# A change to a kernel

A Trainium2 kernel in raw Bass. Each change is traced through the code before it is run; then its result is given, and at the end why.

## The inputs

From the reference program:

~~~python
D_MODEL = 1024
BATCH = 1
SEQ = 512
DEPTH = 2
CHUNK = 64
RMS_EPS = 1e-6
SSM_GROUP = 16
SSM_WIDTH = D_MODEL // 4
SSM_GROUPS = SSM_WIDTH // SSM_GROUP
SSM_STATE = 64
GMLP_HEADS = 4
GMLP_HEAD_DIM = 64
GMLP_WIDTH = GMLP_HEADS * GMLP_HEAD_DIM
GMLP_BLOCK = 128
ATT_HEADS = 8
ATT_HEAD_DIM = 64
ATT_WIDTH = ATT_HEADS * ATT_HEAD_DIM
KV_RANK = 128
IDX_HEADS = 4
IDX_DIM = 64
TOPK_MAX = 256
Q_BLOCK = 128
MIX_WIDTH = SSM_WIDTH + GMLP_WIDTH + ATT_WIDTH
IN_SIZES = (SSM_WIDTH, GMLP_WIDTH, GMLP_WIDTH, ATT_WIDTH, KV_RANK, IDX_HEADS * IDX_DIM, IDX_DIM, IDX_HEADS)
IN_WIDTH = sum(IN_SIZES)
IN_SPLITS = [sum(IN_SIZES[:i + 1]) for i in range(len(IN_SIZES) - 1)]
PEER_HEADS = 8
PEER_KEY_DIM = 128
PEER_N_KEYS = 128
PEER_N_EXPERTS = PEER_N_KEYS * PEER_N_KEYS
PEER_TOPK = 16
PEER_TOKEN_BLOCK = 128
kernel_name = "hybrid_s5_gmlp_dsa_peer_adaln"
~~~

The reference program's inputs, by name, type and shape:

~~~text
x: float32 [1, 512, 1024]
c: float32 [1, 1024]
norm1_g: float32 [2, 1024]
norm2_g: float32 [2, 1024]
w_mod: float32 [2, 1024, 6144]
b_mod: float32 [2, 6144]
w_in: float32 [2, 1024, 1732]
ssm_a_re_log: float32 [2, 16, 64]
ssm_a_im: float32 [2, 16, 64]
ssm_b_re: float32 [2, 16, 64, 16]
ssm_b_im: float32 [2, 16, 64, 16]
ssm_c_re: float32 [2, 16, 16, 64]
ssm_c_im: float32 [2, 16, 16, 64]
ssm_d: float32 [2, 256]
ssm_log_dt: float32 [2, 16]
ssm_w_glu: float32 [2, 256, 256]
ssm_b_glu: float32 [2, 256]
gmlp_w_sp: float32 [2, 4, 128, 128]
gmlp_b_sp: float32 [2, 4, 128]
kv_norm_g: float32 [2, 128]
w_uk: float32 [2, 8, 64, 128]
w_uv: float32 [2, 8, 128, 64]
w_out: float32 [2, 1024, 1024]
peer_w_q: float32 [2, 1024, 1024]
peer_k1: float32 [2, 128, 64]
peer_k2: float32 [2, 128, 64]
peer_u: float32 [2, 16384, 1024]
peer_v: float32 [2, 16384, 1024]
final_g: float32 [1024]
~~~

## The kernel

This version passes the check below. Parts that the changes do not touch are left out, as marked.

~~~python
import math
from contextlib import ExitStack
import numpy as np
import concourse.bass as bass
from concourse import mybir
F32 = mybir.dt.float32
I32 = mybir.dt.int32
U32 = mybir.dt.uint32
ALU = mybir.AluOpType
ACT = mybir.ActivationFunctionType
AXX = mybir.AxisListType.X
D = 1024
T = 128
SEQ = 512
NB = SEQ // T
DEPTH = 2
KT = D // 128
EPS = 1e-6
IN_W = 1732
# ... lines 20 to 25 left out
PAR_W, RAW_W = 2820, 288
NC = 4 * 16 + 12 * 4
NR = 8
NSTEP = T // 4
HS, HE = NSTEP // 2, HK // 2
NWM = 4
WML = 31 + 33 * 16
MOD_EARLY = 4
# ... lines 34 to 37 left out
C_V, C_Q, C_CKV, C_QI, C_KI, C_WI = 512, 768, 1280, 1408, 1664, 1728
GROUPS = [(0, 512), (512, 512), (1024, 512), (1536, IN_W - 1536)]
SHIFT1, SCALE1, GATE1, SHIFT2, SCALE2, GATE2 = range(6)
# ... lines 41 to 58 stand in the diff
    n = (DOTS_FIRST if is_first(b) else DOTS)[stage]
    return n if i is None else n[i]
def mix_by(b, stage, i=None):
    n = (MIX_FIRST if is_first(b) else MIX)[stage]
    return n if i is None else n[i]
NAMES = """x_in idx_moved bsp_in ss1 h_ready hT_ps hT_sb proj_ps proj_sb ki_cached bu_ps bu_used prods y_ps glu_in glu_th
yg_ready z_ps z_th vn_ready ckvn_ready g_ps mix_ready ckvT_ps ckv_cached sc_ps relu_sb qa_ps qa_sb
# ... lines 66 to 72 stand in the diff
        def sb(name, cols, dt=F32, rows=128):
            return ctx.enter_context(nc.sbuf_tensor(name, [rows, cols], dt))
        def ps(name, cols):
            return ctx.enter_context(nc.psum_tensor(name, [128, cols], F32))
        ringU = [sb(f"ringU{i}", D) for i in range(NR)]
        ringV = [sb(f"ringV{i}", D) for i in range(NR)]
        wm = [sb(f"wm{i}", WML) for i in range(2)]
        wring = [sb(f"wring{i}", KT * 512) for i in range(2)]
        modb = sb("modb", 6 * D)
        wk = sb("wk", 4 * D)
        xs, hh, hT = sb("xs", D), sb("hh", D), sb("hT", D)
        mixT = sb("mixT", D)
        pr = sb("pr", 3 * 512 + 260)
        h2g, g2g = sb("h2g", D), sb("g2g", D)
        cosT, sinT = sb("cosT", D), sb("sinT", D)
        BBre, BBim = sb("BBre", 256), sb("BBim", 256)
        nCre, crep = sb("nCre", 256), sb("crep", KT * 32)
# ... lines 90 to 97 left out
        sums = sb("sums", 128)
        ones = sums[0:1, :]
# ... lines 100 to 108 left out
        raw, c_in = wk[:, 0:RAW_W], wk[:, 280:288]
        iota16 = sb("iota16", 16)
        cols = sb("cols", 64)
        it = sb("it", 16, I32)
        state = sb("state", 16)
        py = ps("py", D)
# ... lines 115 to 120 stand in the diff
        def col(i, n=1):
            return cols[:, i:i + n]
        SS1, RS1, SS2, RS2, B128, LIMP, PCOL, HALF = range(8)
        V5, R5, MU, DEN, NM, RD, WSC, CACT = 9, 14, 19, 23, 31, 39, 47, 55
        S = {n: ctx.enter_context(nc.semaphore(n)) for n in NAMES}
        nums = sorted(s.num for s in S.values())
# ... lines 127 to 137 left out
        def legs(eng, leg):
            for n in range(2 * NB + 2):
                l, b = divmod(n, NB)
                mixers = n < 2 * NB
                leg(min(l, 1), b if mixers else None, mixers, LANDU * (n - 1) if 1 <= n <= 2 * NB else None,
                    divmod(n - 2, NB) if n >= 2 else None, n)
        def tiles(n):
            return (HE if n == 1 else 0), LANDV * (n - 1) - LANDV // 2
        def parameter_loads(eng, l):
            eng.dma_start(par[:, :], A["par"][l]).then_inc(S["par_in"], 16)
            eng.dma_start(hh[:, :], A["norm1_g"][l].partition_broadcast(128),
# ... lines 149 to 151 left out
        def _(pool):
            pool.memset(ident[:, :], 0.0).then_inc(consts, 1)
            pool.memset(sums[:, :], 0.0).then_inc(consts, 1)
# ... lines 155 to 165 left out
            for p in range(0, 128, 32):
                pool.wait_ge(consts, 11 + p // 32)
                pool.memset(sums[p:p + 1, :], 1.0).then_inc(consts, 1)
# ... lines 169 to 216 left out
        def _(a):
            a.wait_ge(consts, 19)
            def leg(l, b, mixers, u, v_, g):
# ... lines 220 to 238 left out
                def squashed(half):
                    a.wait_ge(S["act_pre"], half + 1)
                    a.activation(wts[:, half * HE:(half + 1) * HE], wts[:, half * HE:(half + 1) * HE], ACT.Tanh,
                                 scale=GELU_S).then_inc(S["act_th"], 1)
                def turned(half, src):
                    a.wait_ge(S["wT_ps"], half + 1)
                    a.activation(wT[half][:, :], src, ACT.Copy).then_inc(S["wT_sb"], 1)
                    a.wait_ge(S["wT_sb"], half + 1)
                    if half == 0:
                        most[0] = NSTEP // NWM
                def copy(dst, src, sem):
                    a.activation(dst, src, ACT.Copy).then_inc(S[sem], 1)
                def modulation(n0, n1):
                    for m in range(n0, n1, 2):
                        for n in (m, m + 1):
                            a.wait_ge(S["part_ps"], 4 * (n + 1))
                            copy(hT[:, (n % 2) * 512:(n % 2 + 1) * 512], pw[:, (n % 2) * 512:(n % 2 + 1) * 512], "part_sb")
                        for n in (m, m + 1):
# ... lines 257 to 265 stand in the diff
                    a.wait_ge(S["x_in"], 16)
                    a.activation(pr[:, 512:1536], xs[:, :], ACT.Square, accum_out=col(SS1)).then_inc(S["ss1"], 1)
                    columns(mix_by(b, "start"))
                    for n in range(2):
                        a.wait_ge(S["hT_ps"], n + 1)
                        copy(hT[:, n * 512:(n + 1) * 512], pj[n][:, :], "hT_sb")
                    for n in range(4):
                        a.wait_ge(S["proj_ps"], n + 1)
                        wide = 512 if n < 3 else 260
                        copy(pr[:, n * 512:n * 512 + wide], pj[n % 2][:, 0:wide], "proj_sb")
# ... lines 276 to 283 stand in the diff
                    columns(mix_by(b, "states"))
# ... lines 285 to 291 stand in the diff
                    columns(mix_by(b, "gated"))
                    a.wait_ge(S["z_ps"], 1)
# ... lines 294 to 300 stand in the diff
                        a.wait_ge(S["sc_ps"], h + 1)
                        a.activation(wk[:, 2048 + h * 512:2048 + h * 512 + W], pw[:, h * 512:h * 512 + W],
                                     ACT.Relu).then_inc(S["relu_sb"], 1)
                    for n in range(2):
                        a.wait_ge(S["qa_ps"], n + 1)
                        for i in range(4):
                            a.activation(hh[:, n * 512 + i * 128:n * 512 + (i + 1) * 128], pj[n][:, i * 128:(i + 1) * 128], ACT.Copy,
                                         scale=AHD ** -0.5 / SLOPES[2 * i + n]).then_inc(S["qa_sb"], 1)
                    columns(mix_by(b, "picked"))
                    def evac_p(h):
# ... lines 311 to 313 left out
                        copy(hT[:, (h % 2) * 512:(h % 2) * 512 + W], pj[h % 2][:, 0:W], "pt_sb")
                        if h in (3, 7):
# ... lines 316 to 318 left out
                            copy(pr[:, (h // 4) * 512:(h // 4 + 1) * 512], pw[:, 1024:1536], "o_sb")
                    for h in range(AH):
# ... lines 321 to 328 left out
                        if u is not None and h == turnover(b) + 2:
                            turned(0, pw[:, 1536:1664])
                        columns(mix_by(b, "heads", h))
# ... lines 332 to 335 left out
                    copy(mixT[:, 512:1024], pw[:, 1536:2048], "yc_sb")
                    columns(mix_by(b, "values"))
                    a.wait_ge(S["x1_ready"], 2)
# ... lines 339 to 344 stand in the diff
                    columns(mix_by(b, "queries", 0))
                    for n in range(2):
                        a.wait_ge(S["pq_ps"], n + 1)
                        copy(pr[:, n * 512:(n + 1) * 512], pj[n][:, :], "pq_sb")
                        if n == 0:
# ... lines 350 to 357 stand in the diff
                    if u is not None:
                        squashed(0)
                        turned(0, pw[:, 1536:1664])
                if u is not None:
# ... lines 362 to 364 left out
                    turned(1, pj[1][:, 0:128])
# ... lines 366 to 368 left out
        def _(t):
            t.wait_ge(consts, 15)
            def leg(l, b, mixers, u, v_, g):
# ... lines 372 to 374 left out
                def mix(n):
                    if v_ is None and u is None:
                        return
                    while done[0] < min(n, NSTEP if u is not None else HS):
# ... lines 379 to 386 left out
                        for c in range(2):
                            for j in range(4):
                                at = 31 + 33 * (NWM * j + i) - m % HS
                                mm = t.matmul(py[32 * j:32 * j + 32, c * 512:(c + 1) * 512], wm[e % 2][:, at:at + 32],
                                              ringV[(4 * m + j) % NR][:, c * 512:(c + 1) * 512],
                                              start=m == HS, stop=m == HS - 1)
                                if c == 1:
                                    mm.then_inc(S["mixed"], 1)
                        done[0] += 1
                def weights_turned(dst, half):
                    t.wait_ge(S["w_ready"], half + 1)
                    for lo in (0, 64):
                        mm = t.matmul(dst[lo:lo + 64, :], wts[:, half * HE:(half + 1) * HE], ident[:, :], start=True, stop=True)
                    mm.then_inc(S["wT_ps"], 1)
                def turn(dst, src, last=None):
                    m = t.transpose(dst, src, ident[:, :])
                    if last:
                        m.then_inc(S[last], 1)
                wn = [0]
# ... lines 406 to 412 stand in the diff
                    return wring[n % 2]
                def modulation(m):
                    for n in (m, m + 1):
                        wt = weights()
                        if n >= 2:
                            t.wait_ge(S["part_sb"], n - 1)
                        at = (n % 2) * 512
                        for k in range(KT):
                            j = k % 4
                            mm = t.matmul(pw[32 * j:32 * j + 32, at:at + 512], crep[:, k * 32:(k + 1) * 32],
                                          wt[:, k * 512:(k + 1) * 512], start=k < 4, stop=k >= 4)
                            if k >= 4:
                                mm.then_inc(S["part_ps"], 1)
                    for n in (m, m + 1):
                        t.wait_ge(S["part_sb"], n + 1)
                        if n >= 2:
                            t.wait_ge(S["mod_sb"], n - 1)
                        at = 1024 + (n % 2) * 512
                        t.matmul(pw[:, at:at + 512], sums[:, :], hT[:, (n % 2) * 512:(n % 2 + 1) * 512], start=True, stop=False)
# ... lines 432 to 441 stand in the diff
                            modulation(m)
                    mix(mix_by(b, "start"))
                    t.wait_ge(S["h_ready"], 1)
                    for k in range(KT):
                        turn(pj[k // 4][:, (k % 4) * 128:(k % 4 + 1) * 128], hh[:, k * 128:(k + 1) * 128],
                             "hT_ps" if k % 4 == 3 else None)
                    t.wait_ge(S["hT_sb"], 2)
                    def across(dst, wt, gc, c0, width, last=None):
                        for k in range(KT):
                            mm = t.matmul(dst, wt[:, k * gc + c0:k * gc + c0 + width], hT[:, k * 128:(k + 1) * 128],
                                          start=k == 0, stop=k == KT - 1)
                        return mm
                    def along(dst, wt, gc, c0, width):
                        for k in range(KT):
                            mm = t.matmul(dst, hT[:, k * 128:(k + 1) * 128], wt[:, k * gc + c0:k * gc + c0 + width],
                                          start=k == 0, stop=k == KT - 1)
                        return mm
                    wt = weights()
                    for f in range(4):
                        mm = across(pj[0][:, f * 128:(f + 1) * 128], wt, 512, f * 128, 128)
                    mm.then_inc(S["proj_ps"], 1)
                    mix(mix_by(b, "projected", 0))
                    wt = weights()
                    along(pj[1][:, 0:256], wt, 512, 0, 256)
                    for f in range(2):
                        mm = across(pj[1][:, 256 + f * 128:384 + f * 128], wt, 512, 256 + f * 128, 128)
                    mm.then_inc(S["proj_ps"], 1)
                    def injected():
                        t.wait_ge(S["proj_sb"], 1)
                        for ri, BB in enumerate((BBre, BBim)):
                            for j in range(2):
                                for q in range(4):
                                    mm = t.matmul(pw[:, q * 512 + ri * 256 + j * 128:q * 512 + ri * 256 + (j + 1) * 128],
                                                  BB[32 * q:32 * q + 32, j * 128:(j + 1) * 128],
                                                  pr[32 * q:32 * q + 32, j * 128:(j + 1) * 128], start=True, stop=True)
                        mm.then_inc(S["bu_ps"], 1)
                    if not is_first(b):
# ... lines 479 to 481 left out
                    mix(mix_by(b, "projected", 1))
                    wt = weights()
                    for f in range(2):
                        across(pj[0][:, f * 128:(f + 1) * 128], wt, 512, f * 128, 128)
                    along(pj[0][:, 256:384], wt, 512, 256, 128)
                    across(pj[0][:, 384:512], wt, 512, 384, 128).then_inc(S["proj_ps"], 1)
                    mix(mix_by(b, "projected", 2))
                    wt = weights()
                    gc = GROUPS[3][1]
                    t.wait_ge(S["proj_sb"], 2)
                    across(pj[1][:, 0:128], wt, gc, 0, 128)
                    across(pj[1][0:64, 128:256], wt, gc, 128, 64)
                    across(pj[1][64:128, 128:256], wt, gc, 128, 64)
                    along(pj[1][:, 256:260], wt, gc, 192, 4).then_inc(S["proj_ps"], 1)
# ... lines 496 to 502 stand in the diff
                        t.wait_ge(S["bb_in"], 2)
# ... lines 504 to 510 stand in the diff
                        for q in range(4):
                            m = q * 2 + j
                            dst = pj[0][32 * q:32 * q + 32, j * 128:(j + 1) * 128]
                            cs = slice(j * 128 + 32 * q, j * 128 + 32 * q + 32)
# ... lines 515 to 521 stand in the diff
                    t.wait_ge(S["bsp_in"], 16)
                    t.wait_ge(S["ki_cached"], 1)
                    for h in range(4):
                        dst = pj[1][64 * (h % 2):64 * (h % 2) + 64, (h // 2) * 128:(h // 2 + 1) * 128]
                        t.matmul(dst, wk[:, 1024 + h * 64:1088 + h * 64], wsT[:, h * 128:(h + 1) * 128], start=True, stop=False)
                        mm = t.matmul(dst, ones[0:1, 0:64], bsp[0:1, h * 128:(h + 1) * 128], start=False, stop=True)
                    mm.then_inc(S["g_ps"], 1)
# ... lines 529 to 535 stand in the diff
                    for jo in range(2):
                        for ji in range(2):
                            mm = t.matmul(pj[0][:, 256 + jo * 128:384 + jo * 128],
# ... lines 539 to 545 stand in the diff
                    W = seen(b)
                    for h in range(IH if b > 0 else 0):
                        lo = 64 * (h % 2)
                        at = 1408 if h < 2 else 1536
                        t.matmul(pw[:, h * 512:h * 512 + W], pr[lo:lo + 64, at:at + 128], kiT_all[lo:lo + 64, 0:W],
# ... lines 551 to 553 left out
                    for n in range(2):
                        for i in range(4):
                            at = 768 + i * 128 if i < 2 else 1024 + (i - 2) * 128
                            mm = t.matmul(pj[n][:, i * 128:(i + 1) * 128], wuk[64 * n:64 * n + 64, i * 128:(i + 1) * 128],
                                          pr[64 * n:64 * n + 64, at:at + 128], start=True, stop=True)
                        mm.then_inc(S["qa_ps"], 1)
                    mix(mix_by(b, "picked"))
# ... lines 561 to 563 left out
                    def logits(h):
# ... lines 565 to 567 left out
                        t.matmul(pw[:, (h % 2) * 512:(h % 2) * 512 + W], q, ckvT_all[:, 0:W],
                                 start=True, stop=True).then_inc(S["lg_ps"], 1)
                    def values(h):
# ... lines 571 to 579 left out
                        for s in range(b + 1):
                            mm = t.matmul(pw[:, 1024 + (h % 4) * 128:1152 + (h % 4) * 128], ckv_all[:, s * 128:(s + 1) * 128],
                                          hT[:, (h % 2) * 512 + s * 128:(h % 2) * 512 + (s + 1) * 128], start=s == 0, stop=s == b)
                        mm.then_inc(S["o_ps"], 1)
                    logits(0)
                    for h in range(AH):
                        if h + 1 < AH:
                            logits(h + 1)
                        if h >= 1:
                            values(h - 1)
                        if u is not None and h == turnover(b) + 2:
                            weights_turned(pw[:, 1536:1664], 0)
                        mix(mix_by(b, "heads", h))
                    values(AH - 1)
# ... lines 594 to 596 left out
                    for h in range(AH):
                        mm = t.matmul(pw[64 * (h % 2):64 * (h % 2) + 64, 1536 + (h // 2) * 128:1664 + (h // 2) * 128],
                                      wuv[:, h * 64:(h + 1) * 64], pr[:, h * 128:(h + 1) * 128], start=True, stop=True)
                    mm.then_inc(S["yc_ps"], 1)
                    mix(mix_by(b, "values"))
                    t.wait_ge(S["yc_sb"], 1)
                    for n in range(2):
                        wt = weights()
                        for k in range(KT):
                            mm = t.matmul(pj[n][:, :], mixT[:, k * 128:(k + 1) * 128], wt[:, k * 512:(k + 1) * 512],
# ... lines 607 to 612 stand in the diff
                             "h2T_ps" if k % 4 == 3 else None)
                    mix(mix_by(b, "h2"))
                    t.wait_ge(S["h2T_sb"], 2)
                    for n in range(2):
                        wt = weights()
                        for f in range(4):
                            mm = across(pj[n][:, f * 128:(f + 1) * 128], wt, 512, f * 128, 128)
                        mm.then_inc(S["pq_ps"], 1)
                        mix(mix_by(b, "queries", n))
                    t.wait_ge(S["pq_sb"], 2)
                    for half in range(2):
                        for f in range(PH):
                            mm = t.matmul(pw[:, (half * 8 + f) * 128:(half * 8 + f + 1) * 128], pr[64 * half:64 * half + 64, f * 128:(f + 1) * 128],
# ... lines 626 to 631 stand in the diff
                        weights_turned(pw[:, 1536:1664], 0)
                mix(NSTEP)
                if mixers:
                    t.wait_ge(S["routed"], 1)
                    for half in range(2):
                        for lo in (0, 64):
                            t.matmul(pj[0][lo:lo + 64, half * 128:(half + 1) * 128], hT[:, 512 + half * HE:512 + (half + 1) * HE],
                                     ident[:, :], start=True, stop=True)
                if u is not None:
                    weights_turned(pj[1][:, 0:128], 1)
# ... lines 642 to 644 left out
        def _(v):
# ... lines 646 to 652 left out
            def leg(l, b, mixers, u, v_, g):
                done, chained = [0], [0]
                def link(ins):
                    chained[0] += 1
                    ins.then_inc(S["chain"], 1)
                    v.wait_ge(S["chain"], chained[0])
# ... lines 659 to 673 left out
                def activate(half):
                    hs = slice(half * HE, (half + 1) * HE)
                    v.wait_ge(S["dots"], (half + 1) * HE)
# ... lines 677 to 679 left out
                def weigh(half):
                    hs = slice(half * HE, (half + 1) * HE)
                    v.wait_ge(S["act_th"], half + 1)
# ... lines 683 to 685 left out
                def finished():
# ... lines 687 to 689 left out
                    if v_[0] < DEPTH - 1:
                        v.tensor_tensor(xn, xn, py[:, :], ALU.add).then_inc(S["xn_ready"], 1)
# ... lines 692 to 698 left out
                def final_gain():
                    if v_ is not None and v_[0] == DEPTH - 1:
                        v.wait_ge(S["gain_in"], 16)
                        v.scalar_tensor_tensor(xn, xn, col(RS1), wk[:, 2 * D:3 * D], ALU.mult, ALU.mult).then_inc(S["xo_ready"], 1)
                        v.wait_ge(S["xo_ready"], 1)
                def rsqrt(dst, src, bits):
                    tmp = bits.bitcast(F32)
                    link(v.tensor_scalar(bits, src.bitcast(I32), 1, None, ALU.logical_shift_right))
                    link(v.tensor_scalar(dst.bitcast(I32), bits, -1.0, float(0x5f3759df), ALU.mult, ALU.add))
                    for _ in range(3):
                        link(v.scalar_tensor_tensor(tmp, dst, -0.5, dst, ALU.mult, ALU.mult))
                        link(v.tensor_tensor(tmp, tmp, src, ALU.mult))
                        link(v.scalar_tensor_tensor(dst, tmp, 1.5, dst, ALU.add, ALU.mult))
                def sm8(i):
                    return sm[:, i * 8:(i + 1) * 8]
                def exp8(dst, x, lo, hi):
# ... lines 715 to 724 left out
                        link(v.tensor_scalar(p, p, c, None, ALU.add))
                    link(v.tensor_scalar(n, n, 127.0, None, ALU.add))
                    link(v.tensor_copy(q.bitcast(I32), n))
# ... lines 728 to 740 stand in the diff
                    dt, lre, mag = sm8(3), sm8(4), sm8(5)
                    exp8(dt, ldt, -87.0, 88.0)
                    exp8(lre, are, -87.0, 88.0)
# ... lines 744 to 746 left out
                    gathered(dots_by(b, "prepared", 2))
# ... lines 748 to 786 left out
                def parameters(mag, lre, aim, cr, ci, t1, t2):
# ... lines 788 to 845 left out
                    gathered(dots_by(b, "prepared", 9))
# ... lines 847 to 856 left out
                    v.tensor_copy(BBre[:, :], pw[:, 0:256]).then_inc(S["bb_in"], 1)
                    v.tensor_copy(BBim[:, :], pw[:, 256:512]).then_inc(S["bb_in"], 1)
                def gained(i, gain, count):
                    v.scalar_tensor_tensor(mod(i), mod(i), 1.0, gain, ALU.add, ALU.mult).then_inc(S["gained"], 1)
                    v.wait_ge(S["gained"], count)
                def mod(i, c0=0, n=D):
                    return modb[:, i * D + c0:i * D + c0 + n]
                def normed(ss, rs, scale, shift, ready):
                    link(v.tensor_scalar(col(ss), col(ss), 1.0 / D, EPS, ALU.mult, ALU.add))
                    rsqrt(col(rs), col(ss), it[:, 2:3])
                    link(v.scalar_tensor_tensor(hh[:, :], xs[:, :], col(rs), mod(scale), ALU.mult, ALU.mult))
# ... lines 868 to 875 stand in the diff
                        link(v.tensor_scalar(col(B128), col(B128), 128.0, None, ALU.add))
                        link(v.tensor_scalar(col(LIMP), col(LIMP), 128.0, None, ALU.add))
                    gathered(dots_by(b, "start"))
# ... lines 879 to 885 stand in the diff
                    bre, bim = pq[:, :, 0, :], pq[:, :, 1, :]
                    def q4(x):
                        return x.rearrange("p (q x) -> p q x", q=4)
                    t1, t2, t3, t4 = (wk[:, i * D:(i + 1) * D] for i in range(4))
# ... lines 890 to 898 left out
                    gathered(dots_by(b, "projected", 2))
                    for m in range(8):
                        ms = slice(m * 128, (m + 1) * 128)
                        mg = m8[:, m:m + 1].broadcast_to([128, 128])
# ... lines 903 to 905 left out
                    gathered(dots_by(b, "projected", 3))
# ... lines 907 to 913 left out
                    v.tensor_tensor(state[:, 0:8], last(t1), last(t3), ALU.subtract).then_inc(S["state_re"], 1)
# ... lines 915 to 937 left out
                    v.tensor_tensor(mixT[:, 256:512], pj[1][:, 0:256], pr[:, 256:512], ALU.mult).then_inc(S["mix_ready"], 1)
# ... lines 939 to 961 left out
                    if b == 0:
                        link(v.tensor_tensor(D_, am, nd, ALU.add))
                        gathered(dots_by(b, "picked", TOPK // 8 - 1))
                    else:
# ... lines 966 to 973 left out
                        gathered(dots_by(b, "scored"))
                        for r in range(TOPK // 8):
                            link(v.max(top8[:, :], sc))
                            link(v.match_replace(sc, top8[:, :], sc, GONE))
                            gathered(dots_by(b, "picked", r))
# ... lines 979 to 985 stand in the diff
                        v.wait_ge(S["exp_done"], h + 1)
                        link(v.reciprocal(col(RD + h), col(DEN + h)))
                        P = wk[:, 3072 + (h % 2) * 512:3072 + (h % 2) * 512 + W]
                        v.tensor_scalar(P, P, col(RD + h), None, ALU.mult).then_inc(S["p_ready"], 1)
                    for h in range(AH):
# ... lines 991 to 994 left out
                        v.tensor_tensor_reduce(out=L, in0=D_, in1=pw[:, (h % 2) * 512:(h % 2) * 512 + W], scale=-SLOPES[h],
# ... lines 996 to 1003 left out
                        gathered(dots_by(b, "heads", h))
# ... lines 1005 to 1007 left out
                    gathered(dots_by(b, "values"))
                    final_gain()
                    for n in range(2):
                        v.wait_ge(S["out_ps"], n + 1)
                        ns = slice(n * 512, (n + 1) * 512)
# ... lines 1013 to 1070 left out
                    v.tensor_tensor(gw8, cv8, cv8[:, :, 0:1].broadcast_to([128, 8, 16]), ALU.subtract).then_inc(S["top_ready"], 1)
# ... lines 1072 to 1085 left out
                    if v_ is not None:
                        v.wait_ge(S["x_out"], 16)
# ... lines 1088 to 1103 left out
                    v.tensor_tensor(gw8, gw8, cols[:, V5:V5 + 8].unsqueeze(2).broadcast_to([128, 8, 16]), ALU.mult).then_inc(S["routed"], 1)
# ... lines 1105 to 1128 left out
                if mixers:
# ... lines 1130 to 1132 left out
                    if b == 1:
                        note(v.tensor_copy(g2g[:, :], mod(GATE2)))
                meet(v, "dve")
            legs(v, leg)
        @block.sync
        def _(sp):
            sp.wait_ge(consts, 19)
# ... lines 1140 to 1151 stand in the diff
                    if n >= 2:
                        sem, count = users[n - 2]
                        sp.wait_ge(S[sem], count)
                    sp.dma_start(wring[n % 2][:, 0:KT * width].rearrange("p (k c) -> p k c", k=KT),
                                 src.rearrange("(k p) c -> p k c", p=128)[:, :, c0:c0 + width]).then_inc(S[f"w_l{n % 2}"], 16)
                def passed():
# ... lines 1158 to 1161 left out
                    if mixers:
                        sp.wait_ge(S["nmax"], 1)
                    sp.dma_start(wk[:, D:2 * D], x_mix[rows, :]).then_inc(S["x1_loaded"], 16)
                    if gl == DEPTH - 1:
                        if mixers:
                            sp.wait_ge(S["exp_done"], AH)
                        sp.dma_start(wk[:, 2 * D:3 * D], bcast(A["final_g"])).then_inc(S["gain_in"], 16)
                        sp.wait_ge(S["xo_ready"], 1)
                        sp.dma_start(out.rearrange("o s d -> (o s) d")[rows, :], wk[:, D:2 * D]).then_inc(S["x_out"], 16)
                    else:
                        sp.wait_ge(S["xn_ready"], 1)
                        sp.dma_start(x_mid[rows, :], wk[:, D:2 * D]).then_inc(S["x_out"], 16)
# ... lines 1174 to 1201 stand in the diff
                    sp.wait_ge(S["x_out"], 16)
# ... lines 1203 to 1209 stand in the diff
                for s in go.values():
                    sp.sem_inc(s, 1)
            legs(sp, leg)
_INS = ["x", "norm1_g", "norm2_g", "w_mod", "b_mod", "w_in", "gmlp_b_sp", "w_out", "peer_w_q", "peer_u", "peer_v", "final_g"]
# ... lines 1214 to 1241 left out
def kernel(**inputs):
# ... lines 1243 to 1245 left out
    arrays, A = {}, {}
    host = {name: np.ascontiguousarray(inputs[name]) for name in _INS}
    host.update(laid_out(inputs))
    for name, a in host.items():
        arrays[f"in_{name}"] = a
        A[name] = nc.dram_tensor(f"in_{name}", a.shape, mybir.dt.from_np(a.dtype), kind="ExternalInput").ap()
# ... lines 1252 to 1255 left out
~~~

## The check

Each version is built for the chip and then run in the instruction-level simulator with its race detector on. The run must end, and the outputs must be finite and agree with the reference within bounds. A version can fail by a data race, a semaphore race, a deadlock, NaN or inf, wrong values, a read of memory that it has not written, or a refusal by the build. The simulator fills memory that was never written with NaN and refuses most reads of bytes that still belong to an earlier tile.

## Change 1, to the kernel above

~~~diff
--- before.py
+++ after.py
@@ -41,18 +41,20 @@
 DOTS = {"start": 5, "projected": [0, 14, 18, 21], "states": 30, "gated": 34, "scored": 38,
         "picked": [38 + (r + 1) * 10 // 16 for r in range(16)], "heads": [48 + (h + 1) * 26 // 8 for h in range(8)],
         "values": 82, "x1": 83, "queries": 95, "routing": [101, 107, 113, 117, 120, 122, 124]}
-DOTS_FIRST = {"prepared": [1, 2, 5, 9, 12, 16, 20, 24, 28, 31], "start": 14, "projected": [0, 36, 40, 44],
-              "states": 52, "gated": 56, "scored": 58, "picked": [60] * 16,
-              "heads": [60 + (h + 1) * 24 // 8 for h in range(8)], "values": 90, "x1": 91, "queries": 103,
-              "routing": [108, 113, 117, 120, 122, 124, 126]}
+DOTS_FIRST = {"prepared": [3, 4, 7, 10, 13, 16, 19, 22, 25, 28], "start": 2, "projected": [0, 30, 34, 38],
+              "states": 44, "gated": 48, "scored": 54, "picked": [56] * 16,
+              "heads": [56 + (h + 1) * 26 // 8 for h in range(8)], "values": 88, "x1": 89, "queries": 101,
+              "routing": [106, 111, 116, 119, 121, 123, 125]}
 MIX = {"start": 1, "projected": [2, 3, 4, 5], "states": 6, "gated": 7, "picked": 11,
        "heads": [12, 13, 14, 15, 16, 16, 16, 18], "values": 19, "x1": 20, "h2": 21, "queries": [22, 23], "routing": 28}
-MIX_FIRST = dict(MIX, mod=[0, 1, 1, 2, 9, 10, 11, 11, 12, 13, 14, 14], start=3, projected=[4, 6, 7, 8], states=10, gated=12,
-                 picked=15, heads=[15, 16, 16, 16, 18, 19, 19, 20], values=21, x1=22, h2=23, queries=[24, 25], routing=29)
+MIX_FIRST = dict(MIX, mod=[0] * 12, start=1, projected=[2, 4, 5, 7], states=10, gated=12,
+                 picked=14, heads=[14, 15, 16, 16, 16, 17, 18, 19], values=20, x1=21, h2=22, queries=[23, 24], routing=28)
 def is_first(b):
     return b == 0
 def turnover(b):
-    return 1 if is_first(b) else 4
+    return 2 if is_first(b) else 4
+def is_fresh(l, b):
+    return l == 0 and b == 0
 def seen(b):
     return (b + 1) * T
 def dots_by(b, stage, i=None):
@@ -66,7 +68,7 @@
 lg_ps nmax exp_done p_ready pt_ps pt_sb o_ps o_sb yc_ps yc_sb out_ps x1_ready ss2 h2_ready
 h2T_ps h2T_sb pq_ps pq_sb s_ps top_ready gexp routed chain act_pre act_th w_ready wT_ps wT_sb wm_ready dots
 mixed xn_ready x1_loaded x1_saved cc_exp crep_ready e_ready e_ps mod_ps mod_sb gained b_loaded params par_in gain1_in gain2_in part_ps part_sb bb_in w_l0 w_l1
-gain_in state_re xo_ready x_out""".split()
+gain_in state_re xo_ready x_out late_ps late_sb nmod_ps nmod_sb nmod_out0 nmod_out1 late_b mod_in mod_in2""".split()
 def build(nc, A, out):
     ctx = ExitStack()
     with ctx:
@@ -115,6 +117,7 @@
         pj = [ps("pj0", 512), ps("pj1", 512)]
         pw = ps("pw", 4 * 512)
         x_mid = nc.dram_tensor("x_mid", [SEQ, D], F32, kind="Internal").ap()
+        mod_next = nc.dram_tensor("mod_next", [128, 6 * D], F32, kind="Internal").ap()
         x_mix = nc.dram_tensor("x_mix", [SEQ, D], F32, kind="Internal").ap()
         ux = A["peer_u"].rearrange("l e d -> (l e) d")
         vx = A["peer_v"].rearrange("l e d -> (l e) d")
@@ -257,9 +260,21 @@
                             a.wait_ge(S["mod_ps"], n + 1)
                             copy(modb[:, n * 512:(n + 1) * 512], pw[:, 1024 + (n % 2) * 512:1536 + (n % 2) * 512], "mod_sb")
                             columns(mix_by(b, "mod", n))
+                def later(m):
+                    for n in (m, m + 1):
+                        half = slice((n % 2) * 512, (n % 2 + 1) * 512)
+                        a.wait_ge(S["late_ps"], 4 * (n + 1))
+                        copy(ringV[6][:, half], py[:, half], "late_sb")
+                    for n in (m, m + 1):
+                        half = slice((n % 2) * 512, (n % 2 + 1) * 512)
+                        a.wait_ge(S["nmod_ps"], n + 1)
+                        if n >= 2:
+                            a.wait_ge(S[f"nmod_out{n % 2}"], 16 * (n // 2))
+                        copy(ringV[7][:, half], pw[:, half] if m == 0 else pj[n % 2][:, :], "nmod_sb")
                 if mixers:
                     if is_first(b):
                         parameter_loads(a, l)
+                    if is_fresh(l, b):
                         a.wait_ge(S["params"], 16)
                         a.activation(cols[:, CACT:CACT + 8], c_in, ACT.Exp, scale=-1.0).then_inc(S["cc_exp"], 1)
                         modulation(0, MOD_EARLY)
@@ -276,8 +291,9 @@
                         if n < 3:
                             columns(mix_by(b, "projected", n))
                     copy(kiT_all[:, bass.ds(b * T, T)], pj[1][:, 128:256], "ki_cached")
+                    if is_fresh(l, b):
+                        modulation(4, 8)
                     if is_first(b):
-                        modulation(4, 8)
                         a.wait_ge(S["y_ps"], 1)
                         a.dma_start(wk[:, 3 * D:4 * D], A["norm2_g"][l].partition_broadcast(128),
                                     allow_slow_non_contiguous=True).then_inc(S["gain2_in"], 16)
@@ -285,7 +301,7 @@
                     a.wait_ge(S["ckvT_ps"], 1)
                     copy(ckvT_all[:, bass.ds(b * T, T)], pj[1][:, 256:384], "ckv_cached")
                     copy(ckv_all[:, bass.ds(b * T, T)], wk[:, 1664:1792], "ckv_cached")
-                    if is_first(b):
+                    if is_fresh(l, b):
                         modulation(8, 10)
                     a.wait_ge(S["glu_in"], 1)
                     a.activation(wk[:, 256:512], wk[:, 256:512], ACT.Tanh, scale=GELU_S).then_inc(S["glu_th"], 1)
@@ -294,7 +310,7 @@
                     for j in range(2):
                         a.activation(wk[:, 512 + j * 128:640 + j * 128], pj[0][:, 256 + j * 128:384 + j * 128], ACT.Tanh,
                                      scale=0.5, bias=bgh[:, j:j + 1]).then_inc(S["z_th"], 1)
-                    if is_first(b):
+                    if is_fresh(l, b):
                         modulation(10, 12)
                     W = seen(b)
                     for h in range(IH if b > 0 else 0):
@@ -339,6 +355,8 @@
                     columns(mix_by(b, "x1"))
                     a.activation(hT[:, :], xs[:, :], ACT.Square, accum_out=col(SS2)).then_inc(S["ss2"], 1)
                     columns(mix_by(b, "h2"))
+                    if is_fresh(l, b):
+                        later(0)
                     for n in range(2):
                         a.wait_ge(S["h2T_ps"], n + 1)
                         copy(hT[:, n * 512:(n + 1) * 512], pj[n][:, :], "h2T_sb")
@@ -350,8 +368,15 @@
                             columns(mix_by(b, "queries", 1))
                     for _ in range(2):
                         columns(mix_by(b, "routing"))
+                    if is_fresh(l, b):
+                        later(2)
+                        later(4)
+                        later(6)
                     a.wait_ge(S["top_ready"], 1)
                     a.activation(gate_w[:, :], gate_w[:, :], ACT.Exp).then_inc(S["gexp"], 1)
+                    if is_fresh(l, b):
+                        later(8)
+                        later(10)
                 if not mixers:
                     while mixed[0] < HS:
                         columns(min(HS, mixed[0] + NWM))
@@ -406,7 +431,7 @@
                 def weights():
                     n = wn[0]
                     wn[0] += 1
-                    if is_first(b):
+                    if is_fresh(l, b):
                         t.wait_ge(S[f"w_l{n % 2}"], 16 * (n // 2 + 1))
                     elif n >= 2:
                         t.wait_ge(S[f"w_l{n % 2}"], 16 * (n // 2))
@@ -432,10 +457,30 @@
                         t.matmul(pw[:, at:at + 512], ones[0:1, :], modb[0:1, n * 512:(n + 1) * 512],
                                  start=False, stop=True).then_inc(S["mod_ps"], 1)
                         mix(mix_by(b, "mod", n))
+                def later(m):
+                    for n in (m, m + 1):
+                        wt = weights()
+                        half = slice((n % 2) * 512, (n % 2 + 1) * 512)
+                        if n >= 2:
+                            t.wait_ge(S["late_sb"], n - 1)
+                        for k in range(KT):
+                            j = k % 4
+                            mm = t.matmul(py[32 * j:32 * j + 32, half], crep[:, k * 32:(k + 1) * 32],
+                                          wt[:, k * 512:(k + 1) * 512], start=k < 4, stop=k >= 4)
+                            if k >= 4:
+                                mm.then_inc(S["late_ps"], 1)
+                    for n in (m, m + 1):
+                        half = slice((n % 2) * 512, (n % 2 + 1) * 512)
+                        t.wait_ge(S["late_sb"], n + 1)
+                        if n >= 2:
+                            t.wait_ge(S["nmod_sb"], n - 1)
+                        dst = pw[:, half] if m == 0 else pj[n % 2][:, :]
+                        t.matmul(dst, sums[:, :], ringV[6][:, half], start=True, stop=False)
+                        t.matmul(dst, ones[0:1, :], ringV[n // 2][0:1, half], start=False, stop=True).then_inc(S["nmod_ps"], 1)
                 if u is not None:
                     t.wait_ge(S["idx_moved"], 4)
                 if mixers:
-                    if is_first(b):
+                    if is_fresh(l, b):
                         t.wait_ge(S["crep_ready"], 1)
                         t.wait_ge(S["b_loaded"], 16)
                         for m in range(0, MOD_EARLY, 2):
@@ -496,7 +541,8 @@
                     mix(mix_by(b, "projected", 3))
                     if is_first(b):
                         t.wait_ge(S["e_ready"], 1)
-                        t.wait_ge(S["mod_sb"], MOD_EARLY)
+                        if is_fresh(l, b):
+                            t.wait_ge(S["mod_sb"], MOD_EARLY)
                         for i in range(2):
                             turn(pw[:, i * 128:(i + 1) * 128], wk[:, 512 + i * 128:640 + i * 128])
                             turn(pw[:, 256 + i * 128:384 + i * 128], wk[:, 768 + i * 128:896 + i * 128], "e_ps" if i else None)
@@ -504,7 +550,8 @@
                         injected()
                         t.wait_ge(S["bu_used"], 1)
                         t.wait_ge(S["proj_sb"], 4)
-                        modulation(4)
+                        if is_fresh(l, b):
+                            modulation(4)
                     t.wait_ge(S["prods"], 1)
                     t.wait_ge(S["proj_sb"], 3)
                     for j in range(2):
@@ -515,7 +562,7 @@
                             for i, (C, at) in enumerate(((CCre, 0), (nCre, 2048), (nCim, 1024), (nCim, 3072))):
                                 mm = t.matmul(dst, C[:, cs], wk[:, at + m * 128:at + (m + 1) * 128], start=i == 0, stop=i == 3)
                     mm.then_inc(S["y_ps"], 1)
-                    if is_first(b):
+                    if is_fresh(l, b):
                         modulation(6)
                     mix(mix_by(b, "states"))
                     t.wait_ge(S["vn_ready"], 1)
@@ -529,7 +576,7 @@
                     t.wait_ge(S["ckvn_ready"], 1)
                     t.wait_ge(S["mix_ready"], 1)
                     turn(pj[1][:, 256:384], wk[:, 1664:1792], "ckvT_ps")
-                    if is_first(b):
+                    if is_fresh(l, b):
                         modulation(8)
                     mix(mix_by(b, "gated"))
                     t.wait_ge(S["yg_ready"], 1)
@@ -539,7 +586,7 @@
                                           wglu[:, ji * 256 + jo * 128:ji * 256 + (jo + 1) * 128],
                                           wk[:, ji * 128:(ji + 1) * 128], start=ji == 0, stop=ji == 1)
                     mm.then_inc(S["z_ps"], 1)
-                    if is_first(b):
+                    if is_fresh(l, b):
                         modulation(10)
                         t.wait_ge(S["mod_sb"], 12)
                     t.wait_ge(S["bu_used"], 1)
@@ -607,6 +654,9 @@
                                           start=k == 0, stop=k == KT - 1)
                         mm.then_inc(S["out_ps"], 1)
                     mix(mix_by(b, "x1"))
+                    if is_fresh(l, b):
+                        t.wait_ge(S["late_b"], 96)
+                        later(0)
                     t.wait_ge(S["h2_ready"], 1)
                     for k in range(KT):
                         turn(pj[k // 4][:, (k % 4) * 128:(k % 4 + 1) * 128], hh[:, k * 128:(k + 1) * 128],
@@ -626,6 +676,10 @@
                                           kT[64 * half:64 * half + 64, :], start=True, stop=True)
                     mm.then_inc(S["s_ps"], 1)
                     mix(mix_by(b, "routing"))
+                    if is_fresh(l, b):
+                        for m in range(2, 12, 2):
+                            later(m)
+                        t.wait_ge(S["nmod_sb"], 12)
                 if not mixers:
                     mix(HS)
                     if u is not None:
@@ -728,13 +782,15 @@
                     link(v.tensor_scalar(q.bitcast(I32), q.bitcast(I32), 23, None, ALU.logical_shift_left))
                     link(v.tensor_tensor(dst, p, q, ALU.mult))
                 def discretised():
-                    v.wait_ge(S["cc_exp"], 1)
-                    e = cols[:, CACT:CACT + 8]
-                    link(v.tensor_scalar(e, e, 1.0, None, ALU.add))
-                    link(v.reciprocal(e, e))
-                    link(v.tensor_tensor(e, e, c_in, ALU.mult))
-                    v.tensor_copy(crep[:, :].rearrange("p (k m) -> p k m", k=KT),
-                                  e.unsqueeze(2).broadcast_to([128, KT, 32])).then_inc(S["crep_ready"], 1)
+                    v.wait_ge(S["params"], 16)
+                    if l == 0:
+                        v.wait_ge(S["cc_exp"], 1)
+                        e = cols[:, CACT:CACT + 8]
+                        link(v.tensor_scalar(e, e, 1.0, None, ALU.add))
+                        link(v.reciprocal(e, e))
+                        link(v.tensor_tensor(e, e, c_in, ALU.mult))
+                        v.tensor_copy(crep[:, :].rearrange("p (k m) -> p k m", k=KT),
+                                      e.unsqueeze(2).broadcast_to([128, KT, 32])).then_inc(S["crep_ready"], 1)
                     gathered(dots_by(b, "prepared", 0))
                     gathered(dots_by(b, "prepared", 1))
                     are, aim, ldt = (raw[:, 256 + 8 * i:264 + 8 * i] for i in range(3))
@@ -868,8 +924,11 @@
                     v.tensor_tensor(hh[:, :], hh[:, :], mod(shift), ALU.add).then_inc(S[ready], 1)
                 def mixer():
                     if is_first(b):
-                        found = discretised()
-                        v.wait_ge(S["mod_sb"], MOD_EARLY)
+                        if l == 0:
+                            found = discretised()
+                            v.wait_ge(S["mod_sb"], MOD_EARLY)
+                        else:
+                            v.wait_ge(S["mod_in"], 16)
                         v.wait_ge(S["gain1_in"], 16)
                         gained(SCALE1, hh[:, :], 1)
                     else:
@@ -879,7 +938,7 @@
                     v.wait_ge(S["ss1"], 1)
                     normed(SS1, RS1, SCALE1, SHIFT1, "h_ready")
                     if is_first(b):
-                        parameters(*found)
+                        parameters(*(found if l == 0 else discretised()))
                     gathered(dots_by(b, "projected", 1))
                     v.wait_ge(S["bu_ps"], 1)
                     pq = pw[:, :].rearrange("p (q r x) -> p q r x", q=4, r=2)
@@ -979,7 +1038,10 @@
                         link(v.tensor_scalar(D_, sc, -2e38, NEG, ALU.is_gt, ALU.mult))
                         link(v.tensor_tensor(D_, D_, nd, ALU.add))
                     if is_first(b):
-                        v.wait_ge(S["mod_sb"], 10)
+                        if l == 0:
+                            v.wait_ge(S["mod_sb"], 10)
+                        else:
+                            v.wait_ge(S["mod_in2"], 16)
                         v.wait_ge(S["gain2_in"], 16)
                         gained(SCALE2, wk[:, 3 * D:4 * D], 2)
                     def scale_p(h):
@@ -1140,12 +1202,18 @@
             def bcast(row, n=128):
                 return row.partition_broadcast(n)
             def leg(l, b, mixers, u, v_, g):
-                wn = [0 if is_first(b) else 2]
+                fresh = is_fresh(l, b)
+                wn = [0 if fresh else 2]
                 users = [("proj_ps", i + 1) for i in range(4)]
-                if is_first(b):
+                if fresh:
                     users = ([("part_ps", 4 * (i + 1)) for i in range(MOD_EARLY)] + users
                              + [("part_ps", 4 * (i + 1)) for i in range(MOD_EARLY, 12)])
-                users += [("out_ps", 1), ("out_ps", 2), ("pq_ps", 1), ("pq_ps", 2)]
+                users += [("out_ps", 1), ("out_ps", 2)]
+                if fresh:
+                    users += [("late_ps", 4), ("late_ps", 8)]
+                users += [("pq_ps", 1), ("pq_ps", 2)]
+                if fresh:
+                    users += [("late_ps", 4 * (i + 1)) for i in range(2, 12)]
                 def weights(src, c0, width):
                     n = wn[0]
                     wn[0] += 1
@@ -1174,28 +1242,54 @@
                 if mixers:
                     if is_first(b):
                         sp.dma_start(raw, A["raw"][l]).then_inc(S["params"], 16)
+                    if fresh:
                         sp.dma_start(modb[0:1, :], A["b_mod"][l].rearrange("(o n) -> o n", o=1)).then_inc(S["b_loaded"], 16)
                     src = A["x"].rearrange("o s d -> (o s) d") if l == 0 else x_mid
                     sp.dma_start(xs[:, :], src[bass.ds(b * T, T), :]).then_inc(S["x_in"], 16)
-                    if is_first(b):
+                    if is_first(b) and l > 0:
+                        sp.dma_start(modb[:, 0:2 * D], mod_next[:, 0:2 * D]).then_inc(S["mod_in"], 16)
+                        sp.dma_start(modb[:, 2 * D:6 * D], mod_next[:, 2 * D:6 * D]).then_inc(S["mod_in2"], 16)
+                    if fresh:
                         for n in range(MOD_EARLY):
                             weights(A["w_mod"][l], n * 512, 512)
-                    for c0, width in GROUPS if is_first(b) else GROUPS[2:]:
+                    for c0, width in GROUPS if fresh else GROUPS[2:]:
                         weights(A["w_in"][l], c0, width)
                         if c0 == GROUPS[2][0]:
                             sp.dma_start(bsp[0:1, :], A["gmlp_b_sp"][l].rearrange("(o h) t -> o (h t)", o=1)).then_inc(S["bsp_in"], 16)
-                    if is_first(b):
+                    if fresh:
                         for n in range(MOD_EARLY, 12):
                             weights(A["w_mod"][l], n * 512, 512)
+                        for i in range(6):
+                            sp.dma_start(ringV[i][0:1, :], A["b_mod"][1].rearrange("(o n) -> o n", o=1)
+                                         [:, i * D:(i + 1) * D]).then_inc(S["late_b"], 16)
                     for c0 in (0, 512):
                         weights(A["w_out"][l], c0, 512)
                     passed()
+                    def kept(n):
+                        sp.wait_ge(S["nmod_sb"], n + 1)
+                        sp.dma_start(mod_next[:, n * 512:(n + 1) * 512],
+                                     ringV[7][:, (n % 2) * 512:(n % 2 + 1) * 512]).then_inc(S[f"nmod_out{n % 2}"], 16)
+                    if fresh:
+                        for n in range(2):
+                            weights(A["w_mod"][1], n * 512, 512)
                     for c0 in (0, 512):
                         weights(A["peer_w_q"][l], c0, 512)
                     sp.wait_ge(S["x1_ready"], 2)
                     sp.dma_start(x_mix[bass.ds(b * T, T), :], xs[:, :]).then_inc(S["x1_saved"], 16)
-                    for c0, width in GROUPS[:2]:
-                        weights(A["w_in"][l], c0, width)
+                    if fresh:
+                        for n in range(2, 12):
+                            weights(A["w_mod"][1], n * 512, 512)
+                            if n >= 3:
+                                kept(n - 3)
+                    if g + 1 < 2 * NB:
+                        for i, (c0, width) in enumerate(GROUPS[:2]):
+                            weights(A["w_in"][(g + 1) // NB], c0, width)
+                            if fresh:
+                                kept(9 + i)
+                    if fresh:
+                        kept(11)
+                        for i in range(2):
+                            sp.wait_ge(S[f"nmod_out{i}"], 16 * 6)
                 if not mixers:
                     passed()
                 if v_ is not None:
@@ -1203,7 +1297,7 @@
                 if mixers:
                     sp.wait_ge(S["x1_saved"], 16)
                     for i in range(2):
-                        sp.wait_ge(S[f"w_l{i}"], 16 * ((wn[0] - (0 if is_first(b) else 2)) // 2))
+                        sp.wait_ge(S[f"w_l{i}"], 16 * ((wn[0] - (0 if fresh else 2)) // 2))
                 sp.wait_ge(arrive, 4)
                 sp.sem_inc(arrive, -4)
                 sp.sem_clear(range(nums[0], nums[-1] + 1))
~~~

### Trace

1. The diff in order.
 - Constants: DOTS_FIRST and MIX_FIRST retimed, `turnover` 2 for b == 0, new `is_fresh`.
 - NAMES: nine semaphores (`late_ps` to `mod_in2`). New DRAM tensor `mod_next` [128, 6144].
 - Scalar: `later(m)` copies py to ringV[6], then pw or pj to ringV[7]; `modulation` runs only when fresh.
 - Tensor: `later(m)` writes py, then pw (m == 0) or pj; `weights()` counts by is_fresh.
 - Vector: `discretised` is gated on l; in layer 1 it runs after `normed`; waits on `mod_in`, `mod_in2`.
 - Sync: users list, loads of `modb`, the `b_mod` rows, `kept`, next-leg weights, final waits.

2. Weight slots, fresh leg. Sync order: 4 w_mod, 4 w_in, 8 w_mod, 2 w_out, 2 w_mod[1], 2 w_q, 10 w_mod[1], 2 next w_in. That is n = 0..33. Users: 4 + 4 + 8 = 16, then out 2 (16, 17), late 2 (18, 19), pq 2 (20, 21), late 10 (22..31): 32 entries. The last load, n = 33, uses users[31] = late_ps 48. Tensor order: modulation 0, 2; projections; modulation 4..10; out; later(0); queries; later(2..10). It matches.

3. `late_ps` counts. Each n adds 4 (k = 4..7), so 4(n+1) after n, 48 after n = 11. Scalar waits 4(n+1). `late_sb`: one copy per n, in pairs. Tensor for n = 2 waits late_sb 1, whose copy emptied py half 0; at n = 3, late_sb 2. These agree.

4. ringV[6] reuse. The scalar copy of n = 2 overwrites half 0, last read by the sums matmul of n = 0. Its wait is late_ps 12, from matmuls issued after that sums matmul. The Trainium skill says matmuls complete in program order, so the read is finished. But does a wait of late_ps stand for it? It does, by that order.

5. ringV[7] reuse. Copy n = 2 waits nmod_out0 >= 16; `kept(0)` raises it. n = 11 waits nmod_out1 >= 80, from kept 1, 3, 5, 7, 9. Each kept on one parity is issued only after nmod_sb n+1, and the scalar's copy n+2 waited for kept(n). One DMA per semaphore in flight, so thresholds are exact.

6. Is there a cycle? Sync issues late loads n = 2, 3, then kept(0), n = 4 then kept(1), up to n = 11 then kept(8). Load n = 4 needs the slot of n = 2, late_ps 12. Tensor runs both stages of later(2) only with loads 2 and 3. Second part: n = 2 waits late_sb 3, nmod_sb 1. Scalar copy of n = 2 into ringV[7] needs kept(0), issued after load 3. Load 5 needs late_ps 16, fine. Copy n = 3 needs kept(1), issued after load 4, whose condition late_ps 12 is met before. Copy n = 4 needs kept(2), after load 5. Later(4)'s first part waits for loads 4 and 5 and late_sb 3, 4. Copy n = 10 needs kept(8), after load 11, needing slot late_ps 40 from n = 9, present. Load 32 needs late_ps 44 (users[30]); then kept(9), kept(10), kept(11). Copy n = 11 needs kept(9), after load 32, needing the n = 10 matmuls; these wait late_sb 9. Copy late_sb of n = 8 precedes. No cycle.

7. Other semaphores in the tail: Sync before the late loads n = 2 to 11 waits x1_ready 2. Loads 18, 19 need users[16], users[17] = out_ps 1, 2. Then w_q loads need late_ps 4, 8; later(0) needs its weights and late_b 96. `late_b`: six DMAs share one count; waiting for 96 means all landed.

8. ringV ownership. The b_mod rows land in ringV[0..5], row 0. In the fresh leg g = 0, so u and v_ are None; `mix` returns. Does Pool gather into ringV during g = 0? Gathers of V for the next leg would need routing from this leg. `tiles(n)` gives `LANDV * (n - 1) - LANDV // 2`; the Pool body is left out, but expert indices do not exist before the leg's end. Sync waits nmod_out 96 before the meeting, and those last reads follow the ringV reads. These close on the printed lines as far as they go.

9. py in g = 0: no mix, and finished() needs v_. pw in later(0): previous use is yc (1536:2048) and heads; later(0) writes pw[:, 0:1024]. Logits used pw 0:1024, read by vector before p_ready; tensor's yc_sb chain passes after all heads. P·V evacuation uses 1024:1536. Closed. Then scores `s_ps` write pw[:, 0:2048] after pq_sb 2. Scalar order puts later(0) before h2T copies, and pq_sb follows, so pw was read. Closed by scalar queue order and pq_sb: same engine, in-order completion on copies with the semaphore of the later one; the Trainium skill calls ScalarE strict FIFO.

10. pj in later(2) onward: pq copies read pj, and tensor waits pq_sb 2. For n >= 2, nmod_sb n-1 guards reuse: n = 2 waits nmod_sb 1, n = 4 waits 3. After it, `routed` matmuls write pj[0]; tensor waits nmod_sb 12 first. Later(0)'s output in pw leaves pj to out_ps reads and h2 turns, as before. Scalar copies into hT: hT is untouched by later.

11. Does the scalar order deadlock with tensor? Tensor: later(0), wait h2_ready, turns. Scalar: ss2 first, then later(0), then h2T. Vector's h2_ready needs ss2 only. Queries, then s_ps, then later(2). Scalar reaches later(2) after pq copies. `top_ready` needs vector on s_ps, free. Scalar's gexp comes after later(6), which needs kept(4) and its loads: no dependence on gexp. Closed.

12. sums and ones: later uses `sums[:, :]` with row 0, 32, 64, 96 set to 1; ringV[6] is copied on all 128 partitions from py, and the matmuls write all four strips. Same reduction as modulation. `crep` must survive until later; it has its own tensor, `sb("crep", KT * 32)`, written in discretised once. The bias uses ringV[n // 2][0:1, half], which is b_mod[n*512...]. Right values.

13. Layer 1, b = 0 (g = 4). modb loads at the leg's start. Who still reads modb? Here g = 4 also carries u and v_ for layer 0 blocks (3 and 2). `GATE2` is kept in g2g, copied at `b == 1`: vector copies mod(GATE2) at b == 1's end. Legs of g = 4 and g = 5 therefore use the old g2g. Barrier `meet` separates legs. mod_next was written in g = 0 with nmod_out 96 awaited.

14. Layer 1 weights. Leg g = 3 preloads `w_in[(3+1)//4 = 1]` GROUPS[:2]; g = 4 loads GROUPS[2:], wn starts at 2. Users list: proj 4, out 2, pq 2 = 8; loads n = 2..9, users[0..7]. Tensor n >= 2 waits 16*(n//2): n = 2, 16; n = 8, 64. Last leg g = 7 skips n = 8, 9; final wait is (8 - 2)//2 = 3, 48. Middle leg (10 - 2)//2 = 4, 64. Fresh: 34//2 = 17, 272. All agree.

15. raw aliasing in layer 1. `raw = wk[:, 0:RAW_W]`, 288 columns, loaded at leg start. v_ is not None in g = 4: the previous block's finish uses wk[:, D:2D], no overlap with 0:288. Vector's `discretised` now runs after `normed`, still before `bu_ps`. normed uses it[:, 2:3] and cols. c_in is read only at l == 0. In the old order `discretised`'s reads of wk preceded; does anything write wk in between? Projections go to pr; ki and ckvn come later. Scalar's `Square` goes to pr[:, 512:1536], which is a candidate: discretised and parameters may use pr as scratch, but the lines are left out (748 to 845).

16. That question matters: the passing version already runs `parameters` after normed while scalar writes pr, but `discretised` ran before. Its temporaries `sm8` are `sm[:, ...]`, and `sm`'s definition is in left-out lines 90 to 108. In layer 1 scalar writes hT, pr, and kiT_all during this time. If sm aliases pr or hT, a conflict would arise; nothing printed says so. `found` in layer 0 survived normed and Square, so those parts of sm are not in pr 512:1536.

17. Tensor at g = 4: `t.wait_ge(S["e_ready"], 1)`, then transposes into pw[:, 0:512], with the mod_sb wait skipped. pw's other users: with u not None, `weights_turned(pw[:, 1536:1664])` occurs at h == 4, later. `injected` waits proj_sb 1. bb_in waits before injected. The pw reads of the transposes are closed by bb_in 2.

18. Scalar at g = 4: `modulation(4, 8)` gone; then y_ps wait and the norm2 load into wk[3D:4D]. y matmuls read wk at 3072+; y_ps covers this. `gained(SCALE2)` waits mod_in2 16. GATE1 and SHIFT2 are columns 2D.. covered by mod_in2; uses at the x1 step follow it. `gained(SCALE1)` and `normed` need columns 0:2D, covered by mod_in 16.

19. Mix timing. turnover(0) = 2: `weights_turned` at h == 4 on tensor and `turned(0)` at h == 4 on scalar. Tensor needs w_ready 1, after the first half's dots: HE = HK//2. With HK = 128 by DOTS ending 124, HE = 64. DOTS_FIRST heads: 59, 62, 65, 69, 72. h = 2 gives 65 >= 64, which explains 2. Old: 63, 66 gave turnover 1. MIX_FIRST: heads 14, 15, 16, 16, 16, 17. NSTEP = 32, HS = 16; step 17 needs wT[1]-side work from the turned half; after h = 4's turn, mix(16), then 17 at h = 5. Consistent. The scalar's columns at h == 4 come after turned(0), which lifts `most`. "routing" 28 and 125 remain within 32 and 128.

20. DOTS_FIRST order at layer 1: start 2 first, prepared 3, 4, ..., 28, then projected 30. Monotone in the new order. For l = 0, b = 0, u is None, so no dots run. Projected[0] = 0 is a no-op. Ring U pacing: prepared increments of at most 3, with NR = 8. MIX_FIRST projected runs on tensor; tensor waits h_ready after mix 1, and the mix there needs weights of the earlier block on hand.

21. Semaphore count: nine new names. Printed NAMES hold about 115 including the new ones, plus Pool and barrier ones; the Trainium skill gives 256 per core. The clear range is at each leg end; mod_in and late_b waits are all consumed, and mod_in2 was awaited by vector before its arrival at the meeting.

22. Weighing. The riskiest new access is the ringV[7] copy against the store to `mod_next`, closed by `nmod_out{n % 2}`; the next is the modb reload, closed by `mod_in`, `mod_in2` and g2g. The layer-1 move of `discretised` depends on unseen scratch, with no printed conflict. The forecast is that the version passes.

Verdict before the run: it passes the check (chance of passing: 77 in 100).

### Result

The version passed the check. It also gave the right result on a Trainium2 chip.

## Why change 1 passed

A near version failed with a semaphore race:

~~~text
SemaphoreRace: Activation (I-8414) waits for semaphore $188 nmod_out >= 16, which can be met by SP (I-23596) (incremented it to 16) and also by SP (I-23600) (incremented it to 32): on hardware the wait may pass after either.
~~~

From that version to this one:

~~~diff
--- before.py
+++ after.py
@@ -69,5 +69,5 @@
 h2T_ps h2T_sb pq_ps pq_sb s_ps top_ready gexp routed chain act_pre act_th w_ready wT_ps wT_sb wm_ready dots
 mixed xn_ready x1_loaded x1_saved cc_exp crep_ready e_ready e_ps mod_ps mod_sb gained b_loaded params par_in gain1_in gain2_in part_ps part_sb bb_in w_l0 w_l1
-gain_in state_re xo_ready x_out late_ps late_sb nmod_ps nmod_sb nmod_out late_b mod_in mod_in2""".split()
+gain_in state_re xo_ready x_out late_ps late_sb nmod_ps nmod_sb nmod_out0 nmod_out1 late_b mod_in mod_in2""".split()
 def build(nc, A, out):
     ctx = ExitStack()
@@ -270,5 +270,5 @@
                         a.wait_ge(S["nmod_ps"], n + 1)
                         if n >= 2:
-                            a.wait_ge(S["nmod_out"], 16 * (n - 1))
+                            a.wait_ge(S[f"nmod_out{n % 2}"], 16 * (n // 2))
                         copy(ringV[7][:, half], pw[:, half] if m == 0 else pj[n % 2][:, :], "nmod_sb")
                 if mixers:
@@ -680,4 +680,5 @@
                         for m in range(2, 12, 2):
                             later(m)
+                        t.wait_ge(S["nmod_sb"], 12)
                 if not mixers:
                     mix(HS)
@@ -1268,5 +1269,5 @@
                         sp.wait_ge(S["nmod_sb"], n + 1)
                         sp.dma_start(mod_next[:, n * 512:(n + 1) * 512],
-                                     ringV[7][:, (n % 2) * 512:(n % 2 + 1) * 512]).then_inc(S["nmod_out"], 16)
+                                     ringV[7][:, (n % 2) * 512:(n % 2 + 1) * 512]).then_inc(S[f"nmod_out{n % 2}"], 16)
                     if fresh:
                         for n in range(2):
@@ -1281,10 +1282,13 @@
                             if n >= 3:
                                 kept(n - 3)
-                        for n in range(9, 12):
-                            kept(n)
-                        sp.wait_ge(S["nmod_out"], 16 * 12)
                     if g + 1 < 2 * NB:
-                        for c0, width in GROUPS[:2]:
+                        for i, (c0, width) in enumerate(GROUPS[:2]):
                             weights(A["w_in"][(g + 1) // NB], c0, width)
+                            if fresh:
+                                kept(9 + i)
+                    if fresh:
+                        kept(11)
+                        for i in range(2):
+                            sp.wait_ge(S[f"nmod_out{i}"], 16 * 6)
                 if not mixers:
                     passed()
~~~

The place most easily broken is ringV[7], whose two halves are stored to `mod_next` and then overwritten by Activation. The rule comes from the message and from the Trainium skill's DMA page: when two DMAs in flight share a semaphore, a wait can pass on the later one's increments before the earlier has landed.

The near version put all `kept(n)` stores on `nmod_out` and waited for `16 * (n - 1)`. `kept(1)` waits for `nmod_sb` 2, and the weight load before it for `late_ps` 12; neither waits for `kept(0)` to land, so it can be in flight beside `kept(0)`. The message shows this: Activation waits for 16, which SP I-23596 (to 16) and SP I-23600 (to 32) can both meet. Only the `kept` stores raise `nmod_out`, so these are `kept(0)` and `kept(1)`, and the wait for 16 is the one before copy 2.

Here `nmod_out{n % 2}` counts each half alone, and the wait is `16 * (n // 2)`. `kept(2)` needs `nmod_sb` 3. That comes from copy 2, which first waited for `nmod_out0` 16. So one store per semaphore is in flight and every threshold has one source. Copy 11 waits for 80, from stores 1, 3, 5, 7, 9; the closing waits take 96 on each semaphore. The moved `kept(9 + i)` and `kept(11)` keep that order.

The trace in hindsight. Step 5 decided it, with the counts 16, 80 and one store per semaphore.

False details:
- Step 11, later(6) "needs kept(4)": copy 7 waits for `nmod_out1` 48, so `kept(5)` is needed too; there is still no cycle.
- Step 14, Tensor "n = 8, 64": it calls `weights()` eight times outside the fresh leg, n = 0 to 7, so the last wait is 48.
- Step 19, "wT[1]-side work from the turned half": `turned(0)` writes `wT[0]`.
- Step 21, "about 115": the printed names number 93.

Steps 8, 15, 16, 19 (HK = 128) and 21 leaned on left-out lines. The pass settles for the check that no scratch or ring conflict arose there, and the reported chip run gave the right result.

To carry over. When double-buffered halves are stored by DMA and reused, check that each wait's semaphore has only one DMA in flight, or that the wait counts all that are: a wait below the total of two outstanding stores does not say which has landed.
